# A change to a kernel

A Trainium2 kernel in Tile. Each change is traced through the code before it is run; then its result is given, and at the end why.

## The inputs

From the reference program:

~~~python
D_MODEL = 2048
BATCH = 1
SEQ = 256
DEPTH = 2
N_EVEN = (DEPTH + 1) // 2
N_ODD = DEPTH // 2
NORM_EPS = 1e-6
NEG_INF = -1e30
FORCE_SCORE = 1e30
TINY = 1e-30
D_A = D_MODEL
A_DK = 128
A_HEADS = D_A // 128
A_DV = D_A // A_HEADS
A_QK = A_HEADS * A_DK
A_CHUNK = 64
D_B = D_MODEL
B_HEADS = 16
B_DH = D_B // B_HEADS
B_KV = 4
B_HPG = B_HEADS // B_KV
B_KVW = B_KV * B_DH
CMP_LEN = 32
CMP_STRIDE = 16
SEL_LEN = 64
SEL_TOPK = 16
WIN = 512
WIN_QB = 128
SEL_QB = 32
D_RNN = 2560
RG_BLOCKS = 10
RG_BS = D_RNN // RG_BLOCKS
CONV_W = 4
RG_C = 8.0
EVEN_SIZES = (A_QK, A_QK, D_A, D_A, D_B, B_KVW, B_KVW, B_KVW, B_KVW, B_KVW, B_KVW, 3 * B_HEADS, D_B)
EVEN_IN = sum(EVEN_SIZES)
EVEN_SPLIT_AT = tuple(int(v) for v in np.cumsum(EVEN_SIZES)[:-1])
EVEN_MIX = D_A + D_B
kernel_name = "hybrid_hgrn2_nsa_rglru_trunk"
_first_inputs = setup_inputs
_narrow_inputs = setup_inputs
~~~

The reference program's inputs, by name, type and shape:

~~~text
x: float32 [1, 256, 2048]
norm_w: float32 [2, 2048]
final_norm_w: float32 [2048]
even_w_in: float32 [1, 2048, 15408]
even_w_out: float32 [1, 4096, 2048]
hgrn_lb_logits: float32 [1, 2048]
hgrn_norm_w: float32 [1, 2048]
cmp_pe_k: float32 [1, 32, 128]
cmp_w1_k: float32 [1, 4096, 128]
cmp_w2_k: float32 [1, 128, 128]
cmp_pe_v: float32 [1, 32, 128]
cmp_w1_v: float32 [1, 4096, 128]
cmp_w2_v: float32 [1, 128, 128]
odd_w_in: float32 [1, 2048, 5120]
odd_w_out: float32 [1, 2560, 2048]
rg_conv_w: float32 [1, 4, 2560]
rg_conv_b: float32 [1, 2560]
rg_w_a: float32 [1, 10, 256, 256]
rg_b_a: float32 [1, 2560]
rg_w_i: float32 [1, 10, 256, 256]
rg_b_i: float32 [1, 2560]
rg_lambda: float32 [1, 2560]
~~~

## The kernel

This version passes the check below.

~~~python
from contextlib import ExitStack, nullcontext
import numpy as np
import concourse.bass as bass
import concourse.tile as tile
from concourse import mybir
from concourse._compat import with_exitstack
F32 = mybir.dt.float32
F32R = mybir.dt.float32r
U8 = mybir.dt.uint8
AF = mybir.ActivationFunctionType
ALU = mybir.AluOpType
AX = mybir.AxisListType
PSUM = bass.MemoryType.PSUM
P = 128
T = 256
D = 2048
KT = D // P
UC = 256
KC = 4
EPS = 1e-6
WARM = 4
NEG = -1e30
TINY = 1e-30
HEADS = 16
SLOPES = [2.0 ** (-8.0 * (i + 1) / HEADS) for i in range(HEADS)]
SCALE = 128 ** -0.5
RNT = 20
AHEAD = 600
V_NW0, V_NW1, V_FW, V_LB, V_GAIN = 0, 16, 32, 48, 64
V_CW, V_CB, V_BA, V_BI, V_LAM = 80, 160, 180, 200, 220
V_PEK, V_PEV = 240, 272
NV = 304
C_ID, C_D0, C_D1, C_ROW, C_HEAD, NCONST = 0, 128, 400, 928, 929, 931
def shape_constants():
    c = np.zeros((P, NCONST), np.float32)
    i = np.arange(P)
    c[:, C_ID:C_ID + P] = np.eye(P)
    def follows(w, d):
        n = 4 if d else 2
        t = i[(i // w) % n >= max(d, 1)]
        return ((i[:, None] // (n * w) == t[None, :] // (n * w)) & (i[:, None] // w == t[None, :] // w - max(d, 1)))
    m = np.zeros((P, 4, 192), np.float32)
    m[:, 0, :64] = follows(1, 0)
    for r, w in ((1, 2), (2, 8)):
        m[:, r] = np.concatenate([follows(w, d) for d in (1, 2, 3)], axis=1)
    m[:, 3, :64] = follows(32, 0)
    ends = np.arange(16) * 16 + 31
    def dist(t, s):
        d = (t[:, None] - s[None, :]).astype(np.float32)
        return np.where(d >= 0, -d, np.float32(NEG))
    cmp0, cmp1 = dist(i, ends), dist(i + P, ends)
    cmp0[:, 15] = cmp1[:, 15] = NEG
    cmp0[:31] = 0.0
    near, far = dist(i, i), dist(i + P, i)
    c[:, C_D0:C_D0 + 272] = np.concatenate([cmp0, near, near], 1)
    c[:, C_D1:C_D1 + 528] = np.concatenate([cmp1, far, far, near, near], 1)
    c[:, C_ROW] = i >= 31
    for h in range(2):
        c[:, C_HEAD + h] = i // 16 % 2 == h
    return c, m
@with_exitstack
def trunk_kernel(ctx: ExitStack, tc: tile.TileContext, x, vecs, consts, blocks, w_in, w_vg, w_out,
                 w1, w2, o_in, o_gate, o_out, out):
    nc = tc.nc
    V, S, TE = nc.vector, nc.scalar, nc.tensor
    ctx.enter_context(tc.manual_schedule(engines={mybir.EngineType.PE}))
    cst = ctx.enter_context(tc.tile_pool(name="cst", bufs=1))
    raw = ctx.enter_context(tc.tile_pool(name="raw", bufs=4))
    spl = ctx.enter_context(tc.tile_pool(name="spl", bufs=3))
    acc = ctx.enter_context(tc.tile_pool(name="acc", bufs=2, space=PSUM))
    sd = ctx.enter_context(tc.tile_pool(name="sd", bufs=4, space=PSUM))
    def bank():
        return sd.tile([P, 512], F32, name="sb")
    vec = cst.tile([P, NV], F32, name="vec")
    con = cst.tile([P, NCONST], F32, name="con")
    w2_sb = cst.tile([P, 2, P], F32, name="w2_sb")
    hx = cst.tile([P, KT, 2, T], F32R, name="hx")
    rB = cst.tile([P, T], F32, name="rB")
    rT = cst.tile([P, 2], F32, name="rT")
    ssum = cst.tile([P, 2, T], F32, name="ssum")
    ones = cst.tile([P, P], F32, name="ones")
    eps = cst.tile([P, 1], F32, name="eps")
    V.memset(ones, 1.0)
    V.memset(eps, EPS)
    ident = con[:, C_ID:C_ID + P]
    def vcol(base, n=1):
        return vec[:, base:base + n]
    beside = []
    def start(chain):
        beside.append([chain, 0])
        advance(beside[-1])
    def advance(entry):
        try:
            entry[1] = next(entry[0])
        except StopIteration:
            beside.remove(entry)
    def tick():
        for entry in list(beside):
            entry[1] -= 1
            if entry[1] <= 0:
                advance(entry)
    def drain():
        while beside:
            tick()
    def split(dst_h, dst_l, src):
        S.copy(dst_h, src)
        V.tensor_tensor(dst_l, src, dst_h, op=ALU.subtract)
    def chunk(src, cols=KC * UC, pool=spl):
        r = raw.tile([P, KC * UC], F32, name="wr")
        nc.sync.dma_start(r[:, :cols] if len(src.shape) == 2 else
                          r[:, :cols].rearrange("p (k c) -> p k c", k=src.shape[1]), src)
        w = pool.tile([P, 2, KC * UC], F32R, name="w")
        with tc.high_priority(offset=AHEAD):
            split(w[:, 0, :cols], w[:, 1, :cols], r[:, :cols])
        return w
    def mm3(o, ah, al, bh, bl, start, stop):
        TE.matmul(o, ah, bh, start=start, stop=False, skip_group_check=True)
        TE.matmul(o, ah, bl, start=False, stop=False, skip_group_check=True)
        TE.matmul(o, al, bh, start=False, stop=stop, skip_group_check=True)
    def mm2(o, a, b, start, stop):
        TE.matmul(o, a[:, 0], b, start=start, stop=False, skip_group_check=True)
        TE.matmul(o[:, 0], a[:, 1], b[:, 0], start=False, stop=stop, skip_group_check=True)
    def unit_chunks(ps, srcs, act, cs, tok=False):
        last = len(srcs) - 1
        for c in cs:
            w = first_chunk.pop() if first_chunk else chunk(srcs[c])
            for n in range(2):
                for k in range(KC):
                    a = act(c * KC + k)
                    ns = slice(n * P, n * P + P)
                    wk = w[:, :, k * UC:(k + 1) * UC]
                    first, final = c == 0 and k == 0 and ps not in begun, c == last and k == KC - 1
                    if tok:
                        mm2(ps[:, n], a[:, :, ns], wk, first, final)
                    else:
                        mm2(ps[:, n], wk[:, :, ns], a, first, final)
            tick()
    def unit(srcs, act, tok=False):
        ps = acc.tile([P, 2, 2, T], F32, name="ps")
        unit_chunks(ps, srcs, act, range(len(srcs)), tok)
        return ps
    def two_units(srcs, act):
        pss = [acc.tile([P, 2, 2, T], F32, name="ps") for _ in srcs]
        n = len(srcs[0])
        for cs in (range(n - 1), (n - 1,)):
            for ps, s in zip(pss, srcs):
                unit_chunks(ps, s, act, cs)
        return pss
    def normed(dst, ps, pool, name="sg"):
        t = pool.tile([P, 2, T], F32, name=name)
        S.copy(t, ps[:, :, 1])
        V.tensor_tensor(dst, ps[:, :, 0], t, op=ALU.add)
        V.tensor_tensor(dst, dst, rB2(), op=ALU.mult)
    def normed_tok(dst, ps, pool, name="sg"):
        t = pool.tile([P, 2, UC], F32, name=name)
        for j in range(2):
            S.activation(t[:, j], ps[:, j, 1], AF.Copy, scale=rT[:, j:j + 1])
            V.scalar_tensor_tensor(dst[:, j], ps[:, j, 0], rT[:, j:j + 1], t[:, j], op0=ALU.mult, op1=ALU.add)
    def scaled_split(k, src, wcol):
        S.activation(hx[:, k, 0], src, AF.Copy, scale=wcol)
        V.scalar_tensor_tensor(hx[:, k, 1], src, wcol, hx[:, k, 0], op0=ALU.mult, op1=ALU.subtract)
    x_in = []
    def x_tile(pieces=1):
        c, n = len(x_in), KC // pieces
        xt = x0.tile([P, KC, T], F32, name="xt", bufs=4)
        x_in.append(xt)
        for i in range(0, KC, n):
            nc.sync.dma_start(xt[:, i:i + n], x[:, c * KC + i:c * KC + i + n])
            with tc.high_priority(offset=AHEAD):
                for j in range(i, i + n):
                    scaled_split(c * KC + j, xt[:, j], vcol(V_NW0 + c * KC + j))
            yield
    def begin(src, pieces):
        r = raw.tile([P, KC * UC], F32, name="wr")
        w = spl.tile([P, 2, KC * UC], F32R, name="w")
        n = KC * UC // pieces
        xs = x_tile(pieces)
        for i in range(pieces):
            cs = slice(i * n, (i + 1) * n)
            nc.sync.dma_start(r[:, cs], src[:, cs])
            with tc.high_priority(offset=AHEAD):
                split(w[:, 0, cs], w[:, 1, cs], r[:, cs])
            next(xs)
        first_chunk.append(w)
    first_chunk, begun = [], []
    def h_act(k):
        if k // KC >= len(x_in):
            next(x_tile())
        return hx[:, k]
    def unit_gate():
        ps = acc.tile([P, 2, 512], F32, name="ps")
        cols = UC + 48
        for k0 in range(0, KT, 3):
            n = min(3, KT - k0)
            w = chunk(w_vg[k0:k0 + n].rearrange("k p c -> p k c"), n * cols)
            for j in range(2):
                for k in range(n):
                    a = h_act(k0 + k)
                    ws = slice(k * cols, (k + 1) * cols)
                    ts = slice(j * P, (j + 1) * P)
                    mm3(ps[:, j, :cols], a[:, 0, ts], a[:, 1, ts], w[:, 0, ws], w[:, 1, ws],
                        k0 + k == 0, k0 + k == KT - 1)
            tick()
        return ps
    def even_unit(u, tok=False):
        u -= u > 46
        srcs = [w_in[u, c] for c in range(KT // KC)]
        return unit(srcs, h_act, tok)
    def rB2(n=2):
        return rB.unsqueeze(1).broadcast_to([P, n, T])
    def rms_scale(also_tokens):
        ps = bank()
        for i in range(1 if also_tokens else 2):
            TE.matmul(ps[:, :T], ones, ssum[:, i], start=(i == 0), stop=(also_tokens or i == 1))
        S.activation(rB, ps[:, :T], AF.Sqrt, bias=eps, scale=1.0 / D)
        V.reciprocal(rB, rB)
        if also_tokens:
            p2 = bank()
            for j in range(2):
                TE.matmul(p2[:, 2 * j:2 * j + 2], ssum[:, 0, j * P:(j + 1) * P], ones[:, 0:2],
                          start=(j == 0), stop=(j == 1), skip_group_check=True)
            S.activation(rT, p2.rearrange("p (a b) -> p a b", b=2)[:, 0:2, 0], AF.Sqrt, bias=eps, scale=1.0 / D)
            V.reciprocal(rT, rT)
    def layer_0_scale():
        part = x0.tile([P, 4, T], F32, name="part")
        for c, xt in enumerate(x_in):
            sq = x0.tile([P, KC, T], F32, name="sq", bufs=2)
            S.activation(sq, xt, AF.Square)
            V.tensor_reduce(part[:, c], sq.rearrange("p k t -> p t k"), axis=AX.X, op=ALU.add)
        V.tensor_tensor(part[:, 0:2], part[:, 0:2], part[:, 2:4], op=ALU.add)
        V.tensor_tensor(ssum[:, 0], part[:, 0], part[:, 1], op=ALU.add)
        yield 2
        rms_scale(True)
    nc.sync.dma_start(vec, vecs)
    tc.swap_default_side()
    yp = tc.alloc_tile_pool(name="yp", bufs=10)
    kv = tc.alloc_tile_pool(name="kv", bufs=1)
    tc.swap_default_side()
    x0 = tc.alloc_tile_pool(name="x0", bufs=1)
    def gated(pool, ps, name="tmp"):
        g = pool.tile([P, 2, T], F32, name=name)
        normed(g, ps, pool)
        s = pool.tile([P, 2, T], F32, name="sg")
        S.activation(s, g, AF.Tanh, scale=0.5)
        V.scalar_tensor_tensor(g, s, 1.0, g, op0=ALU.add, op1=ALU.mult)
        return g
    KH = kv.tile([P, 4, 528], F32R, name="KH")
    KL = kv.tile([P, 4, 528], F32R, name="KL")
    VH = kv.tile([P, 2, 2, 512], F32R, name="VH")
    VL = kv.tile([P, 2, 2, 512], F32R, name="VL")
    CV = kv.tile([96, 4, P], F32R, name="CV")
    gates = kv.tile([P, 2, 48], F32, name="gates")
    begin(w_in[40, 0], 2)
    kc_ps = [acc.tile([P, 2, 2, T], F32, name="ps") for _ in range(2)]
    zeros = cst.tile([P, 512], F32, name="zeros")
    V.memset(zeros, 0.0)
    for n in range(WARM):
        TE.matmul(kc_ps[n // 2][:, n % 2].rearrange("p a t -> p (a t)"), ones, zeros, start=True, stop=True,
                  skip_group_check=True)
    begun.extend(kc_ps)
    for c in range(KT // KC):
        for u in range(2):
            unit_chunks(kc_ps[u], [w_in[40 + u, i] for i in range(KT // KC)], h_act, (c,))
            if (c, u) == (2, 0):
                h_act(12)
        if c == 2:
            start(layer_0_scale())
    drain()
    x0.release()
    tc.swap_default_side()
    cm = tc.alloc_tile_pool(name="cm", bufs=2)
    nc.sync.dma_start(w2_sb, w2)
    kcs = []
    for which, vpe in ((0, V_PEK), (1, V_PEV)):
        kc = cm.tile([P, 66, 16], F32, name="kc")
        V.tensor_copy(kc[:, 64:66], vcol(vpe, 32).rearrange("p (a b) -> p a b", b=16))
        for u in range(2):
            ps = kc_ps[u] if which == 0 else even_unit(42 + u)
            normed(kc[:, 32 * u:32 * u + 32].rearrange("p (g m) b -> p g (m b)", g=2), ps, cm)
        kcs.append(kc)
    nc.sync.dma_start(con, consts)
    masks = cst.tile([P, 4, 192], U8, name="masks")
    lb = cst.tile([P, KT], F32, name="lb")
    lb1 = cst.tile([P, KT], F32, name="lb1")
    mk = cm.tile([P, 4, 192], F32, name="mk", bufs=1)
    nc.sync.dma_start(mk, blocks)
    V.tensor_copy(masks, mk)
    e = cm.tile([P, KT], F32, name="e", bufs=1)
    z = cm.tile([P, KT], F32, name="z", bufs=1)
    V.tensor_tensor(e, vcol(V_LB, 16), vcol(V_LB, 16), op=ALU.subtract)
    S.activation(e, e, AF.Exp)
    V.reciprocal(z, e)
    V.tensor_tensor(e, e, z, op=ALU.mult)
    V.tensor_tensor(lb, e, e, op=ALU.subtract)
    V.tensor_scalar(lb1, lb, -1.0, 1.0, op0=ALU.mult, op1=ALU.add)
    lam = vcol(V_LAM, RNT)
    ab = cm.tile([P, RNT], F32, name="ab", bufs=1)
    ex = cm.tile([P, RNT], F32, name="ex", bufs=1)
    zz = cm.tile([P, RNT], F32, name="zz", bufs=1)
    z2 = cm.tile([P, RNT], F32, name="z2", bufs=1)
    po = cm.tile([P, RNT], F32, name="po", bufs=1)
    cpos = cst.tile([P, RNT], F32, name="cpos")
    cneg = cst.tile([P, RNT], F32, name="cneg")
    V.tensor_scalar(ab, lam, -1.0, None, op0=ALU.mult)
    V.tensor_tensor(ab, ab, lam, op=ALU.max)
    S.activation(ex, ab, AF.Exp, scale=-1.0)
    V.tensor_scalar(z2, ex, 2.0, None, op0=ALU.add)
    V.reciprocal(z2, z2)
    V.tensor_tensor(zz, ex, z2, op=ALU.mult)
    V.tensor_tensor(z2, zz, zz, op=ALU.mult)
    V.memset(po, 1.0 / 19.0)
    for n in range(17, 0, -2):
        V.tensor_tensor(po, po, z2, op=ALU.mult)
        V.tensor_scalar(po, po, 1.0 / n, None, op0=ALU.add)
    V.tensor_tensor(po, po, zz, op=ALU.mult)
    V.tensor_scalar(ab, lam, -1.0, 0.0, op0=ALU.mult, op1=ALU.max)
    V.scalar_tensor_tensor(ab, po, 2.0, ab, op0=ALU.mult, op1=ALU.add)
    V.tensor_scalar(cpos, ab, 8.0, None, op0=ALU.mult)
    V.tensor_scalar(cneg, ab, -8.0, None, op0=ALU.mult)
    def compress(which, kc):
        pc = bank()
        for c in range(4):
            r = cm.tile([P, KC * UC], F32, name="w1", bufs=2)
            nc.sync.dma_start(r, w1[which, c])
            for i in range(8):
                b = 8 * c + i
                TE.matmul(pc[:, 66 * (b // 16):66 * (b // 16) + 66], r[:, i * P:(i + 1) * P], kc[:, :, b % 16],
                          start=(b == 0), stop=(b == 31), skip_group_check=True)
            yield 1
        ts = cm.tile([P, 2, 66], F32, name="cs", bufs=1)
        S.copy(ts, pc[:, :132].rearrange("p (a b) -> p a b", a=2))
        bias = cm.tile([P, 1], F32, name="cb", bufs=1)
        V.tensor_tensor(bias, ts[:, 0, 64:65], ts[:, 1, 65:66], op=ALU.add)
        hp = cm.tile([P, 4, 16], F32, name="hp", bufs=1)
        sg = cm.tile([P, 4, 16], F32, name="hs", bufs=1)
        V.memset(hp, 0.0)
        V.tensor_tensor(hp[:, :, 0:15], ts[:, 0, 0:64].rearrange("p (g m) -> p g m", g=4)[:, :, 0:15],
                        ts[:, 1, 0:64].rearrange("p (g m) -> p g m", g=4)[:, :, 1:16], op=ALU.add)
        V.tensor_scalar(hp[:, :, 0:15], hp[:, :, 0:15], bias, None, op0=ALU.add)
        S.activation(sg, hp, AF.Sigmoid)
        V.tensor_tensor(hp, hp, sg, op=ALU.mult)
        yield 2
        pc = bank()
        if which == 0:
            TE.matmul(pc[:, :64], w2_sb[:, 0], hp.rearrange("p g m -> p (g m)"), start=True, stop=True)
            cv = cm.tile([P, 4, 16], F32, name="cv", bufs=1)
            S.copy(cv, pc[:, :64].rearrange("p (g m) -> p g m", g=4))
            split(KH[:, :, 0:16], KL[:, :, 0:16], cv)
        else:
            hp6 = cm.tile([P, 4, 6, 16], F32, name="hp6", bufs=1)
            V.tensor_copy(hp6, hp.unsqueeze(2).broadcast_to([P, 4, 6, 16]))
            for g in range(4):
                TE.matmul(pc[:96, g * P:g * P + P], hp6[:, g].rearrange("p a m -> p (a m)"), w2_sb[:, 1],
                          start=(g == 0), stop=(g == 3), skip_group_check=True)
            cw = cm.tile([96, 4, P], F32, name="cw", bufs=1)
            S.copy(cw, pc[:96].rearrange("p (g d) -> p g d", g=4))
            S.copy(CV, cw)
            V.tensor_tensor(CV[64:96], cw[64:96], CV[64:96], op=ALU.subtract)
    start(compress(0, kcs[0]))
    for br, u0 in ((0, 44), (1, 48)):
        for u in range(2):
            ps = even_unit(u0 + u)
            t = cm.tile([P, 2, T], F32, name="tmp")
            normed(t, ps, cm)
            tv = t.rearrange("p g (b s) -> p g b s", b=2)
            def dst(k):
                return k[:, 2 * u:2 * u + 2, 16:528].rearrange("p g (b r s) -> p g b r s", b=2, r=2)[:, :, :, br]
            split(dst(KH), dst(KL), tv)
        if br == 0:
            start(compress(1, kcs[1]))
    for br, u0 in ((0, 46), (1, 50)):
        for u in range(2):
            t = cm.tile([P, 2, UC], F32, name="tmp")
            if br == 0 and u == 0:
                ps = unit_gate()
                for j in range(2):
                    S.activation(t[:, j], ps[:, j, :UC], AF.Copy, scale=rT[:, j:j + 1])
                    S.activation(gates[:, j], ps[:, j, UC:UC + 48], AF.Sigmoid, scale=rT[:, j:j + 1])
                V.tensor_scalar(gates, gates, 0.5, None, op0=ALU.mult)
            else:
                normed_tok(t, even_unit(u0 + u, tok=True), cm)
            split(VH[:, br, :, u * UC:(u + 1) * UC], VL[:, br, :, u * UC:(u + 1) * UC], t)
    drain()
    cm.release()
    at = tc.alloc_tile_pool(name="at", bufs=2)
    tc.swap_default_side()
    def attention(p, qh, ql):
        g = p // 2
        probs = []
        pc = at.tile([P, 2, 3, 2, 16], F32, name="pc")
        yield 2 + (p == 7)
        for j in range(2):
            nk = 272 if j == 0 else 528
            dd = con[:, C_D0:C_D0 + 272] if j == 0 else con[:, C_D1:C_D1 + 528]
            pr = at.tile([P, 2, nk], F32, name=f"pr{j}")
            mx = at.tile([P, 2, 3], F32, name="mx")
            zs = at.tile([P, 2, 3], F32, name="zs")
            def branch(h, br):
                return (pr[:, h, 0:16] if br == 0 else
                        pr[:, h, 16:nk].rearrange("p (b r s) -> p b r s", r=2, s=P)[:, :, br - 1])
            for h in range(2):
                qs = slice(j * P, (j + 1) * P)
                c0 = 0
                for wdt in ((272,) if j == 0 else (272, 256)):
                    ps = bank()
                    ks = slice(c0, c0 + wdt)
                    mm3(ps[:, :wdt], qh[:, h, qs], ql[:, h, qs], KH[:, g, ks], KL[:, g, ks], True, True)
                    V.scalar_tensor_tensor(pr[:, h, ks], dd[:, ks], SLOPES[2 * p + h] / SCALE, ps[:, :wdt],
                                           op0=ALU.mult, op1=ALU.add)
                    c0 += wdt
                V.tensor_reduce(mx[:, h, 1:3], pr[:, h, 16:nk].rearrange("p (b r s) -> p r b s", r=2, s=P),
                                axis=AX.XY, op=ALU.max)
                if j == 1 and h == 0:
                    yield 1
            V.tensor_reduce(mx[:, :, 0], pr[:, :, 0:16], axis=AX.X, op=ALU.max)
            V.tensor_scalar(mx, mx, -SCALE, None, op0=ALU.mult)
            for h in range(2):
                for br in range(3):
                    S.activation(branch(h, br), branch(h, br), AF.Exp, bias=mx[:, h, br:br + 1], scale=SCALE,
                                 accum_out=zs[:, h, br:br + 1])
            V.reciprocal(zs, zs)
            V.tensor_tensor(zs, zs, gates[:, j, 6 * p:6 * p + 6].rearrange("p (h b) -> p h b", h=2), op=ALU.mult)
            if j == 0:
                V.tensor_tensor(zs[:, :, 0], zs[:, :, 0],
                                con[:, C_ROW:C_ROW + 1].broadcast_to([P, 2]), op=ALU.mult)
            for h in range(2):
                V.tensor_scalar(pc[:, j, :, h], branch(h, 0).unsqueeze(1).broadcast_to([P, 3, 16]), zs[:, h, 0:1], None,
                                op0=ALU.mult)
                for br in range(1, 3):
                    V.tensor_scalar(branch(h, br), branch(h, br), zs[:, h, br:br + 1], None, op0=ALU.mult)
            probs.append(pr)
            yield 1 + j
        vs = slice(g * P, g * P + P)
        todo = []
        for j, pr in enumerate(probs):
            tiles = [(br, b) for br in range(2) for b in range(j + 1)]
            parts = []
            for b0 in range(0, len(tiles), 2):
                pt = bank()
                for i, (br, b) in enumerate(tiles[b0:b0 + 2]):
                    c0 = 16 + b * 256 + br * P
                    for h in range(2):
                        TE.transpose(pt[:, 256 * i + P * h:256 * i + P * h + P], pr[:, h, c0:c0 + P], ident)
                th = at.tile([P, 512], F32R, name="th")
                tl = at.tile([P, 512], F32R, name="tl")
                split(th, tl, pt)
                for i, (br, b) in enumerate(tiles[b0:b0 + 2]):
                    hs_ = slice(256 * i, 256 * i + 256)
                    parts.append((VH[:, br, b, vs], VL[:, br, b, vs], th[:, hs_], tl[:, hs_]))
            todo.append(parts)
            if j == 1:
                pt = bank()
                for i in range(2):
                    TE.transpose(pt[:96, i * P:i * P + P], pc[:, i].rearrange("p a h m -> p (a h m)"), ident)
                ct = at.tile([96, 2, 2, P], F32R, name="ct")
                for h in range(2):
                    src = pt[:96, 0:T].rearrange("p (j t) -> p j t", j=2)
                    hm = con[:96, C_HEAD + h:C_HEAD + h + 1]
                    S.activation(ct[:, :, h], src, AF.Copy, scale=hm)
                    V.scalar_tensor_tensor(ct[32:64, :, h], src[32:64], hm[32:64], ct[32:64, :, h],
                                           op0=ALU.mult, op1=ALU.subtract)
            yield 3 - j
        po = bank()
        for j, parts in enumerate(todo):
            for n, part in enumerate(parts):
                mm3(po[:, 256 * j:256 * j + 256], *part, j == 0 and n == 0, False)
            if j == 1:
                TE.matmul(po, CV[:, g], ct.rearrange("p j h t -> p (j h t)"), start=False, stop=True,
                          skip_group_check=True)
            yield 1
        y = at.tile([P, 2, T], F32, name="tmp")
        V.tensor_tensor(y.rearrange("p h (j t) -> p j h t", j=2), po.rearrange("p (j h t) -> p j h t", j=2, h=2),
                        sils[p].rearrange("p h (j t) -> p j h t", j=2), op=ALU.mult)
        yB.append(y_parts(y))
    def y_parts(y):
        yx = yp.tile([P, 2, 2, T], F32R, name="yx")
        split(yx[:, :, 0], yx[:, :, 1], y)
        return yx
    def hgrn_products(p):
        return (lambda: even_unit(8 + p)), (lambda: even_unit(p)), (lambda: even_unit(16 + p, tok=True))
    def query(p):
        ps = even_unit(32 + p)
        t = at.tile([P, 2, T], F32, name="tmp")
        normed(t, ps, at)
        qh = at.tile([P, 2, T], F32R, name="qh")
        ql = at.tile([P, 2, T], F32R, name="ql")
        split(qh, ql, t)
        start(attention(p, qh, ql))
    def gate(p):
        sils.append(gated(at, even_unit(52 + p), "sil"))
    yB, yA, sils = [], [], []
    for p in range(7):
        query(p)
        if p < 6:
            gate(p)
    query(7)
    gate(6)
    gate(7)
    first = list(hgrn_products(0))
    first[:2] = [lambda ps=f(): ps for f in first[:2]]
    drain()
    at.release()
    kv.release()
    tc.swap_default_side()
    X1 = tc.alloc_tile_pool(name="X1", bufs=1)
    tc.swap_default_side()
    x1 = X1.tile([P, KT, T], F32, name="x1")
    def y_act(ys):
        return lambda k: ys[k // 2][:, k % 2]
    def out_proj_b():
        for u in range(8):
            us = slice(2 * u, 2 * u + 2)
            xr = hg.tile([P, 2, T], F32, name="tmp")
            nc.sync.dma_start(xr, x[:, us])
            ps = unit([w_out[u, 4 + c] for c in range(4)], y_act(yB))
            V.tensor_tensor(x1[:, us], ps[:, :, 0], xr, op=ALU.add)
            V.tensor_tensor(x1[:, us], ps[:, :, 1], x1[:, us], op=ALU.add)
    hg = tc.alloc_tile_pool(name="hg", bufs=2)
    def hgrn_pair(p, ps_f, ps_q, ps_v):
        ps = ps_f()
        g = hg.tile([P, 2, T], F32, name="tmp")
        normed(g, ps, hg)
        f = hg.tile([P, 4, P], F32, name="f")
        k = hg.tile([P, 4, P], F32, name="k")
        f2 = f.rearrange("p (h j) t -> p h (j t)", h=2)
        k2 = k.rearrange("p (h j) t -> p h (j t)", h=2)
        S.activation(f2, g, AF.Sigmoid)
        S.activation(k2, g, AF.Sigmoid, scale=-1.0)
        for h in range(2):
            c = slice(2 * p + h, 2 * p + h + 1)
            V.tensor_scalar(f2[:, h], f2[:, h], lb1[:, c], lb[:, c], op0=ALU.mult, op1=ALU.add)
            V.tensor_scalar(k2[:, h], k2[:, h], lb1[:, c], None, op0=ALU.mult)
        V.tensor_scalar(f, f, TINY, None, op0=ALU.max)
        ps = ps_q()
        g = hg.tile([P, 2, T], F32, name="tmp")
        normed(g, ps, hg)
        s = hg.tile([P, 2, T], F32, name="sg")
        S.activation(s, g, AF.Sigmoid)
        q = hg.tile([P, 4, 192], F32, name="q")
        V.tensor_tensor(q[:, :, 0:P], g.rearrange("p h (j t) -> p (h j) t", t=P),
                        s.rearrange("p h (j t) -> p (h j) t", t=P), op=ALU.mult)
        v = hg.tile([P, 2, UC], F32, name="v")
        start(hgrn(p, q, f, k, v))
        normed_tok(v, ps_v(), hg)
    def hgrn(p, q, f, k, v):
        def halves(t, w):
            return t.rearrange("p j (n a w) -> p (j n) a w", a=2, w=w)
        qe = q[:, :, 0:P].rearrange("p j (n a) -> p j n a", a=2)
        fe = f.rearrange("p j (n a) -> p j n a", a=2)
        qo = q[:, :, P:192]
        qg = hg.tile([P, 4, P], F32, name="qg")
        kg = hg.tile([P, 4, P], F32, name="kg")
        qge = qg.rearrange("p j (n a) -> p j n a", a=2)
        kge = kg.rearrange("p j (n a) -> p j n a", a=2)
        ke = k.rearrange("p j (n a) -> p j n a", a=2)
        V.tensor_tensor(qo, qe[:, :, :, 1], fe[:, :, :, 1], op=ALU.mult)
        V.tensor_tensor(qge[:, :, :, 0], qe[:, :, :, 0], fe[:, :, :, 0], op=ALU.mult)
        V.tensor_tensor(qge[:, :, :, 1], qo, fe[:, :, :, 0], op=ALU.mult)
        V.tensor_tensor(kge[:, :, :, 0], ke[:, :, :, 0], fe[:, :, :, 1], op=ALU.mult)
        V.tensor_copy(kge[:, :, :, 1], ke[:, :, :, 1])
        gend = hg.tile([P, 4 * 64], F32, name="g2")
        V.tensor_tensor(gend.rearrange("p (j n) -> p j n", j=4), fe[:, :, :, 0], fe[:, :, :, 1], op=ALU.mult)
        att = hg.tile([P, 4, P], F32, name="att")
        yield 3
        odd = att.rearrange("p j (n a) -> p j n a", a=2)[:, :, :, 1]
        for b in range(2):
            ps = bank()
            for i in range(2):
                j = 2 * b + i
                TE.matmul(ps[:, 192 * i:192 * i + 192], k[:, j], q[:, j], start=(i == 0), stop=(i == 1),
                          skip_group_check=True)
            pv = ps[:, :384].rearrange("p (j c) -> p j c", j=2)
            V.tensor_tensor(att[:, 2 * b:2 * b + 2], pv[:, :, 0:P],
                            ident.unsqueeze(1).broadcast_to([P, 2, P]), op=ALU.mult)
            V.copy_predicated(odd[:, 2 * b:2 * b + 2], masks[:, 0, 0:64].unsqueeze(1).broadcast_to([P, 2, 64]),
                              pv[:, :, P:192])
        def grow(w, gend):
            nb = 4 * P // (2 * w)
            gp = gend.rearrange("p (n a) -> p n a", a=2)
            qv, kv_ = halves(qg, w), halves(kg, w)
            V.tensor_tensor(qv[:, :, 1], qv[:, :, 1], gp[:, :, 0:1].broadcast_to([P, nb, w]), op=ALU.mult)
            V.tensor_tensor(kv_[:, :, 0], kv_[:, :, 0], gp[:, :, 1:2].broadcast_to([P, nb, w]), op=ALU.mult)
            if w < 64:
                g2 = hg.tile([P, nb], F32, name=f"g{2 * w}", bufs=1)
                V.tensor_tensor(g2, gp[:, :, 0], gp[:, :, 1], op=ALU.mult)
                return g2
        for m, w in ((1, 2), (2, 8)):
            n = P // (4 * w)
            qx = hg.tile([P, 4, 192], F32, name="qx")
            x1_ = qx[:, :, 0:96].rearrange("p j (n c) -> p j n c", n=n)
            x2_ = qx[:, :, 96:160].rearrange("p j (n c) -> p j n c", n=n)
            x3_ = qx[:, :, 160:192].rearrange("p j (n c) -> p j n c", n=n)
            qv = qg.rearrange("p j (n c) -> p j n c", n=n)
            kv_ = kg.rearrange("p j (n c) -> p j n c", n=n)
            gv = gend.rearrange("p (j n a) -> p j n a", j=4, a=4)
            def q_(b):
                return qv[:, :, :, b * w:b * w + w]
            def k_(b):
                return kv_[:, :, :, b * w:b * w + w]
            def g_(b):
                return gv[:, :, :, b:b + 1].broadcast_to([P, 4, n, w])
            S.copy(x1_, qv[:, :, :, w:])
            V.tensor_tensor(x2_[:, :, :, 0:w], q_(2), g_(1), op=ALU.mult)
            V.tensor_tensor(x2_[:, :, :, w:], q_(3), g_(2), op=ALU.mult)
            V.tensor_tensor(x3_, x2_[:, :, :, w:], g_(1), op=ALU.mult)
            yield 1
            pss = []
            for h in range(2):
                ps = bank()
                for i in range(2):
                    TE.matmul(ps[:P - w, 192 * i:192 * i + 192], kg[:, 2 * h + i, 0:P - w], qx[:, 2 * h + i],
                              start=(i == 0), stop=(i == 1), skip_group_check=True)
                pss.append(ps)
            V.tensor_tensor(q_(1), q_(1), g_(0), op=ALU.mult)
            V.tensor_tensor(q_(2), x2_[:, :, :, 0:w], g_(0), op=ALU.mult)
            V.tensor_tensor(q_(3), x3_, g_(0), op=ALU.mult)
            g2 = hg.tile([P, 3, 4 * n], F32, name=f"g{w}")
            gf = gend.rearrange("p (n a) -> p n a", a=4)
            V.tensor_tensor(g2[:, 0], gf[:, :, 2], gf[:, :, 3], op=ALU.mult)
            V.tensor_tensor(g2[:, 1], gf[:, :, 1], g2[:, 0], op=ALU.mult)
            V.tensor_tensor(g2[:, 2], gf[:, :, 0], g2[:, 1], op=ALU.mult)
            V.tensor_tensor(k_(2), k_(2), g_(3), op=ALU.mult)
            for b in range(2):
                gb = g2[:, 1 - b].rearrange("p (j n) -> p j n", j=4).unsqueeze(3).broadcast_to([P, 4, n, w])
                V.tensor_tensor(k_(b), k_(b), gb, op=ALU.mult)
            gend = g2[:, 2]
            s1 = P - w
            for h in range(2):
                av = att[:s1, 2 * h:2 * h + 2].rearrange("p j (n c) -> p j n c", n=n)
                pv = pss[h][:s1, 0:384].rearrange("p (j c) -> p j c", j=2)
                c0 = 0
                for d in range(1, 4):
                    cols = 32 * (4 - d)
                    V.copy_predicated(av[:, :, :, d * w:],
                                      masks[:s1, m, c0:c0 + cols].rearrange("p (n c) -> p n c", n=n).unsqueeze(1)
                                      .broadcast_to([s1, 2, n, cols // n]),
                                      pv[:, :, c0:c0 + cols].rearrange("p j (n c) -> p j n c", n=n))
                    c0 += cols
            if w == 2:
                yield 1
        yield 1
        ps = bank()
        w = 32
        for j in range(4):
            TE.matmul(ps[:P - w, 64 * j:64 * j + 64], kg[:, j, 0:P - w],
                      qg[:, j].rearrange("p (n a w) -> p n a w", a=2, w=w)[:, :, 1],
                      start=(j == 0), stop=(j == 3), skip_group_check=True)
        gend = grow(w, gend)
        V.copy_predicated(att[:P - w].rearrange("p j (n a w) -> p j n a w", a=2, w=w)[:, :, :, 1],
                          masks[:P - w, 3, 0:64].rearrange("p (n w) -> p n w", w=w).unsqueeze(1)
                          .broadcast_to([P - w, 4, 2, w]),
                          ps[:P - w, 0:256].rearrange("p (j n w) -> p j n w", j=4, w=w))
        yield 1
        ps = bank()
        for j in range(4):
            TE.matmul(ps[:64, 64 * j:64 * j + 64], kg[:, j, 0:64], qg[:, j, 64:128],
                      start=(j == 0), stop=(j == 3), skip_group_check=True)
        S.copy(att[:64, :, 64:128], ps[:64, :256].rearrange("p (j c) -> p j c", j=4))
        grow(64, gend)
        yield 1
        ps = bank()
        for h in range(2):
            TE.matmul(ps[:, P * h:P * h + P], kg[:, 2 * h], qg[:, 2 * h + 1], start=(h == 0), stop=(h == 1),
                      skip_group_check=True)
        far = hg.tile([P, 2, P], F32, name="far", bufs=1)
        S.copy(far, ps[:, :256].rearrange("p (h c) -> p h c", h=2))
        yield 1
        po = bank()
        for h in range(2):
            vs = slice(h * P, h * P + P)
            o0 = po[:, 256 * h:256 * h + P]
            o1 = po[:, 256 * h + P:256 * h + 2 * P]
            TE.matmul(o0, att[:, 2 * h], v[:, 0, vs], start=(h == 0), stop=True, skip_group_check=True)
            TE.matmul(o1, att[:, 2 * h + 1], v[:, 1, vs], start=False, stop=False, skip_group_check=True)
            TE.matmul(o1, far[:, h], v[:, 0, vs], start=False, stop=True, skip_group_check=True)
        pov = po.rearrange("p (j d) -> p j d", d=P)
        o2 = hg.tile([P, 4, P], F32, name="wk")
        m = hg.tile([P, 4], F32, name="m")
        S.activation(o2, pov, AF.Square)
        V.tensor_reduce(m, o2, axis=AX.X, op=ALU.add)
        S.activation(m, m, AF.Sqrt, bias=eps, scale=1.0 / P)
        V.reciprocal(m, m)
        on = hg.tile([P, 4, P], F32, name="wk")
        V.tensor_tensor(on, pov, m.unsqueeze(2).broadcast_to([P, 4, P]), op=ALU.mult)
        yield 3
        pt = bank()
        for j in range(4):
            TE.transpose(pt[:, P * j:P * j + P], on[:, j], ident)
        ot = yp.tile([P, 2, T], F32, name="yx")
        for h in range(2):
            S.activation(ot[:, h], pt[:, T * h:T * h + T], AF.Copy, scale=vcol(V_GAIN + 2 * p + h))
        ots.append(ot)
    ots = []
    for p in range(8):
        hgrn_pair(p, *(first if p == 0 else hgrn_products(p)))
        if p == 1:
            out_proj_b()
    for p in range(8):
        g = gated(hg, even_unit(24 + p))
        V.scalar_tensor_tensor(g, g, 0.5, ots[p], op0=ALU.mult, op1=ALU.mult)
        yA.append(y_parts(g))
    hg.release()
    def add_squares(u, pool):
        s = pool.tile([P, 2, T], F32, name="sg")
        S.activation(ssum if u == 0 else s, x1[:, 2 * u:2 * u + 2], AF.Square)
        if u:
            V.tensor_tensor(ssum, ssum, s, op=ALU.add)
    at = tc.alloc_tile_pool(name="od", bufs=2)
    for u in range(8):
        ps = unit([w_out[u, c] for c in range(4)], y_act(yA))
        us = slice(2 * u, 2 * u + 2)
        for i in range(2):
            V.tensor_tensor(x1[:, us], ps[:, :, i], x1[:, us], op=ALU.add)
        for k in (2 * u, 2 * u + 1):
            scaled_split(k, x1[:, k], vcol(V_NW1 + k))
        add_squares(u, at)
    def layer_1_scale():
        yield 3
        rms_scale(False)
    start(layer_1_scale())
    hs = []
    def rg_block(n, ps):
        xp = at.tile([P, 2, T + 3], F32, name="xp")
        V.memset(xp[:, :, 0:3], 0.0)
        normed(xp[:, :, 3:], ps, at)
        xc = at.tile([P, 2, T], F32, name="xc")
        for i in range(2):
            c = 2 * n + i
            V.tensor_scalar(xc[:, i], xp[:, i, 3:], vcol(V_CW + 60 + c), vcol(V_CB + c), op0=ALU.mult, op1=ALU.add)
            for j in range(3):
                V.scalar_tensor_tensor(xc[:, i], xp[:, i, j:j + T], vcol(V_CW + 20 * j + c), xc[:, i],
                                       op0=ALU.mult, op1=ALU.add)
        ch = at.tile([P, 2, T], F32R, name="xch")
        cl = at.tile([P, 2, T], F32R, name="xcl")
        split(ch, cl, xc)
        w = chunk(o_gate[n], pool=at)
        yield 8
        r = at.tile([P, 2, T], F32, name="r")
        ig = at.tile([P, 2, T], F32, name="ig")
        for m, (dst, vb) in enumerate(((r, V_BA), (ig, V_BI))):
            pg = bank()
            for i in range(2):
                for k in range(2):
                    ws = slice(m * 512 + k * 256 + i * P, m * 512 + k * 256 + i * P + P)
                    mm3(pg[:, i * T:(i + 1) * T], w[:, 0, ws], w[:, 1, ws], ch[:, k], cl[:, k], i == 0 and k == 0, k == 1)
            for i in range(2):
                S.activation(dst[:, i], pg[:, i * T:(i + 1) * T], AF.Sigmoid, bias=vcol(vb + 2 * n + i))
        a = at.tile([P, 2, T], F32, name="a")
        for i in range(2):
            c = 2 * n + i
            S.activation(a[:, i], r[:, i], AF.Exp, scale=cneg[:, c:c + 1])
            S.activation(r[:, i], r[:, i], AF.Tanh, scale=cpos[:, c:c + 1])
        m = at.tile([P, 2, T], F32, name="m")
        S.activation(m, a, AF.Square)
        V.scalar_tensor_tensor(m, m, 1.0, r, op0=ALU.add, op1=ALU.mult)
        V.tensor_scalar(m, m, 0.0, None, op0=ALU.max)
        S.activation(m, m, AF.Sqrt)
        V.tensor_tensor(ig, ig, xc, op=ALU.mult)
        V.tensor_tensor(m, m, ig, op=ALU.mult)
        hr = at.tile([P, 2, T], F32, name="hr", bufs=4)
        for i in range(2):
            V.tensor_tensor_scan(hr[:, i], a[:, i], m[:, i], 0.0, op0=ALU.mult, op1=ALU.add)
        hs.append(hr)
    yO = []
    for m in range(12):
        if m < 10:
            start(rg_block(m, unit([o_in[m, c] for c in range(4)], h_act)))
        if m >= 2:
            n = m - 2
            g = gated(at, unit([o_in[10 + n, c] for c in range(4)], h_act))
            V.scalar_tensor_tensor(g, g, 0.5, hs[n], op0=ALU.mult, op1=ALU.mult)
            yO.append(y_parts(g))
    total = bank()
    def sum_squares(sq, first, final):
        TE.matmul(total[:, :T], ones, sq, start=first, stop=final)
    def all_but_last():
        V.tensor_tensor(ssum[:, 0], ssum[:, 0], ssum[:, 1], op=ALU.add)
        yield 2
        sum_squares(ssum[:, 0], True, False)
    for u in range(8):
        if u == 7:
            start(all_but_last())
        if u == 0:
            early = two_units([[o_out[v, c] for c in range(5)] for v in range(2)], y_act(yO))
        ps = early[u] if u < 2 else unit([o_out[u, c] for c in range(5)], y_act(yO))
        if u < 7:
            us = slice(2 * u, 2 * u + 2)
            for i in range(2):
                V.tensor_tensor(x1[:, us], ps[:, :, i], x1[:, us], op=ALU.add)
            add_squares(u, at)
        for n in range(2):
            k = 2 * u + n
            if u == 7:
                sq = at.tile([P, 2, T], F32, name="sg")
                for i in range(2):
                    V.tensor_tensor(x1[:, k], ps[:, n, i], x1[:, k], op=ALU.add)
                S.activation(sq[:, 0], x1[:, k], AF.Square)
                sum_squares(sq[:, 0], False, n == 1)
            V.tensor_scalar(x1[:, k], x1[:, k], vcol(V_FW + k), None, op0=ALU.mult)
    S.activation(rB, total[:, :T], AF.Sqrt, bias=eps, scale=1.0 / D)
    after = nullcontext()
    for j in range(2):
        ts = slice(j * P, (j + 1) * P)
        with after:
            V.reciprocal(rB[:, ts], rB[:, ts])
        for c in range(4):
            cs = slice(4 * c, 4 * c + 4)
            done = V.tensor_tensor(x1[:, cs, ts], x1[:, cs, ts], rB[:, ts].unsqueeze(1).broadcast_to([P, 4, P]),
                                   op=ALU.mult)
            nc.sync.dma_start(out[:, cs, ts], x1[:, cs, ts])
        after = tc.issue_after(done.ins)
    at.release()
    X1.release()
    yp.release()
def _units(w, kc=KC):
    k, c = w.shape
    w = w.reshape(k // (P * kc), kc, P, c // UC, UC)
    return np.ascontiguousarray(w.transpose(3, 0, 2, 1, 4)).reshape(c // UC, k // (P * kc), P, kc * UC)
def _cols(v):
    return np.asarray(v).reshape(-1, P).T
def layout(i):
    i = {k: np.asarray(v) for k, v in i.items()}
    wi = i["even_w_in"][0]
    consts, blocks = shape_constants()
    v0, g0 = 46 * UC, 52 * UC
    vecs = np.concatenate(
        [_cols(i["norm_w"][0]), _cols(i["norm_w"][1]), _cols(i["final_norm_w"]), _cols(i["hgrn_lb_logits"][0]),
         _cols(i["hgrn_norm_w"][0])] + [_cols(i["rg_conv_w"][0, j]) for j in range(4)] +
        [_cols(i["rg_conv_b"][0]), _cols(i["rg_b_a"][0]), _cols(i["rg_b_i"][0]), _cols(i["rg_lambda"][0]),
         i["cmp_pe_k"][0].T, i["cmp_pe_v"][0].T], axis=1)
    w1 = np.stack([i["cmp_w1_k"][0], i["cmp_w1_v"][0]]).reshape(2, 4, 8, P, P).transpose(0, 1, 3, 2, 4)
    gate = np.stack([i["rg_w_a"][0], i["rg_w_i"][0]], axis=1)
    gate = gate.reshape(10, 2, 2, P, 256).transpose(0, 3, 1, 2, 4).reshape(10, P, 1024)
    return {
        "x": i["x"][0].T.reshape(KT, P, T).transpose(1, 0, 2),
        "vecs": vecs,
        "consts": consts,
        "blocks": blocks,
        "w_in": _units(np.concatenate([wi[:, :v0], wi[:, v0 + UC:g0], wi[:, g0 + 48:]], axis=1)),
        "w_vg": np.concatenate([wi[:, v0:v0 + UC], wi[:, g0:g0 + 48]], axis=1).reshape(KT, P, UC + 48),
        "w_out": _units(i["even_w_out"][0]),
        "w1": w1.reshape(2, 4, P, 1024),
        "w2": np.stack([i["cmp_w2_k"][0], i["cmp_w2_v"][0]], axis=1),
        "o_in": _units(i["odd_w_in"][0]),
        "o_gate": gate,
        "o_out": _units(i["odd_w_out"][0]),
    }
def kernel(**inputs):
    import concourse.bacc as _bacc
    import concourse.tile as _tile
    from concourse import mybir as _mybir
    from concourse.bass_utils import run_bass_kernel_spmd as _run
    nc = _bacc.Bacc("TRN2", target_bir_lowering=False, num_devices=1)
    arrays, args = {}, []
    for name, a in layout(inputs).items():
        a = np.ascontiguousarray(a)
        arrays[f"in_{name}"] = a
        args.append(nc.dram_tensor(f"in_{name}", a.shape, _mybir.dt.from_np(a.dtype), kind="ExternalInput").ap())
    args.append(nc.dram_tensor("out_0", (P, KT, T), _mybir.dt.float32, kind="ExternalOutput").ap())
    with _tile.TileContext(nc) as tc:
        trunk_kernel(tc, *args)
    r = _run(nc, [arrays], core_ids=[0])
    got = np.asarray(r.results[0]["out_0"])
    return np.ascontiguousarray(got.transpose(1, 0, 2).reshape(D, T).T).reshape(1, T, D)
~~~

## The check

Each version is built for the chip and then run in the instruction-level simulator with its race detector on. The run must end, and the outputs must be finite and agree with the reference within bounds. A version can fail by a data race, a semaphore race, a deadlock, NaN or inf, wrong values, a read of memory that it has not written, or a refusal by the build. The simulator fills memory that was never written with NaN and refuses most reads of bytes that still belong to an earlier tile. Tile gives a tile its slot at its first write; tiles of one tag take their slots in the order in which the code first writes them, while other ready work may be reordered; a deadlock over slots is found when the kernel is built. The race detector takes semaphore waits and drains, with what follows from them, as order. Queue order serves between TensorE's matmuls and transposes, except in the row-tile case below; on another engine it does not order a compute instruction's write after an earlier compute instruction's read, whatever the distance. It also counts as data races, when nothing orders them, two engines on one PSUM bank and 32-partition quadrant, reads included; two matmuls from different row tiles of one tiling mode into one bank and quadrant; and two Pool instructions in which different Q7 cores both read or both write the same 16 partitions, the cores being counted from each operand's start partition. A wait on an engine's compute instruction covers its earlier compute instructions. Most reads of SBUF or PSUM bytes last written under another tensor's name are refused, padding included.

## Change 1, to the kernel above

~~~diff
--- before.py
+++ after.py
@@ -18,7 +18,7 @@
 UC = 256
 KC = 4
 EPS = 1e-6
-WARM = 4
+WARM = 10
 NEG = -1e30
 TINY = 1e-30
 HEADS = 16
@@ -250,12 +250,12 @@
     VL = kv.tile([P, 2, 2, 512], F32R, name="VL")
     CV = kv.tile([96, 4, P], F32R, name="CV")
     gates = kv.tile([P, 2, 48], F32, name="gates")
-    begin(w_in[40, 0], 2)
+    begin(w_in[40, 0], 4)
     kc_ps = [acc.tile([P, 2, 2, T], F32, name="ps") for _ in range(2)]
-    zeros = cst.tile([P, 512], F32, name="zeros")
+    zeros = cst.tile([P, 512], F32R, name="zeros")
     V.memset(zeros, 0.0)
     for n in range(WARM):
-        TE.matmul(kc_ps[n // 2][:, n % 2].rearrange("p a t -> p (a t)"), ones, zeros, start=True, stop=True,
+        TE.matmul(kc_ps[n // 2 % 2][:, n % 2].rearrange("p a t -> p (a t)"), zeros[:, :P], zeros, start=True, stop=True,
                   skip_group_check=True)
     begun.extend(kc_ps)
     for c in range(KT // KC):
~~~

### Trace

1. The hunks in order.
 - `WARM` goes from 4 to 10, which sets the number of warm-up matmuls into the two `ps` tiles of `acc`.
 - `begin(w_in[40, 0], 2)` becomes 4 pieces. It touches one `wr` slot, one `w` slot, one `xt` slot and `hx`.
 - `zeros` becomes F32R with the same bytes in `cst`. Its writer is still `V.memset(zeros, 0.0)`.
 - The warm-up matmul indexes `kc_ps[n // 2 % 2]` and takes `zeros[:, :P]` as its stationary operand in place of `ones`.

2. Does the index stay in a list of two? n=0,1 give tile 0, n=2,3 tile 1, n=4,5 tile 0, n=6,7 tile 1 and n=8,9 tile 0. The half is `n % 2`. Every `[P, 512]` fp32 output fills exactly one 2 KiB bank, so all four banks are covered and some are covered again. No index leaves the list.

3. Do repeated writes to a bank race? All are TensorE instructions over the full 128 rows. The Trainium skill says matmuls start and complete in program order, and no separate row tiles are involved. The PE stream is also under `manual_schedule`. Each write has `start=True`, so it clears the bank's bits, overwrites, and sets them again.

4. What does the first real product find there? `begun.extend(kc_ps)` makes `first` False for c=0, k=0, so `mm2` accumulates onto the warm-up result. Zeros times zeros is 0 in any fp32 form, and all 512 columns and 128 partitions have their bits set. The seed is therefore 0, as with `ones` times `zeros` before, and values do not move.

5. The four pieces in `begin`: n = 1024 // 4 = 256, so `cs` is 0:256, 256:512, 512:768 and 768:1024. `src` is `[P, 1024]`, so each DMA matches its destination. In `x_tile(4)`, n = 4 // 4 = 1 and i runs 0, 1, 2, 3. The first `next(xs)` allocates `xt`, appends it to `x_in` and loads `x[:, 0:1]`, then `scaled_split(0, ...)` writes `hx[:, 0]`. The last one does i=3 and `hx[:, 3]`. Four calls meet four yields, so no StopIteration arises.

6. Is anything read before its piece? The first `unit_chunks` pops `w` and reads columns 0:1024, all written by four splits. `h_act(0..3)` sees `len(x_in)` = 1, so no second tile is asked for. `h_act(4)` then takes the next one with pieces=1. The `wr` tag has four slots and `w` has three, each using one here, so no slot cycle appears. The `high_priority` block closes before each yield.

7. Is the matmul form legal? The stationary operand is F32R `[P, 128]` and the moving operand F32R `[P, 512]`, with 512 fp32 outputs in one bank. The existing `mm2` already pairs F32R with F32R over `[P, 2, 256]`, the same column count. Both operands share a dtype, and `zeros[:, :P]` lies in the written range. `ones` is still written, and `rms_scale` still reads it with F32.

8. Who writes `zeros`, and is that write legal? `V.memset(zeros, 0.0)` now has an F32R output. Everywhere else F32R tiles are filled by computing instructions: `S.copy(dst_h, src)`, `tensor_tensor` with subtract, `S.activation`, `scalar_tensor_tensor`. Each remaining memset goes to F32: `ones`, `eps`, `hp`, `po`, `xp[:, :, 0:3]`. A fill with an F32R output is thus a new instruction form in this kernel. The Trainium skill does not say whether a memset takes float32r; its page lists the fill as bf16, fp8 or uint32. float32r is a matmul reading of fp32 data, so a fill instruction may lack it as an output type and fail an operand check. No printed line closes this.

9. Ordering of that write: Tile tracks the tile, so all ten matmuls wait for the memset on VectorE. Nothing rewrites `zeros` in `cst`. Its size is 2 KiB per partition as before, so space does not change.

10. Weighing: indices, accumulation seed, piece loops, slots and ordering all close. The one open place is the F32R memset of step 8, which would be met at build time before anything runs. The forecast leans narrowly to a refusal by the build there. If the builder accepts that form, everything else should pass, with the accumulation onto warmed banks closed by `start=True` on zero products.

Verdict before the run: the build refuses it (chance of passing: 45 in 100).

### Result

The version was refused by the build.

~~~text
AssertionError: memset: ap has dtype dt.float32r, which MEMSET cannot write (the compiler back end fails NEFF generation with NCC_IXCG864, an ISA check); memset a float32 bitcast of the access pattern instead, ap.bitcast(dt.float32), which fills it with the constant's float32 bits (a float32r matmul truncates the low 12 mantissa bits of whatever the tile holds)
  line 861, in kernel: trunk_kernel(tc, *args)
  line 256, in trunk_kernel: V.memset(zeros, 0.0)
~~~

## Trying a fix

Step 8 found it: `V.memset(zeros, 0.0)`, line 256 of the message, got its float32r output from the retyped `zeros`, and MEMSET cannot write that dtype. The repair must fill the same bytes through a float32 bitcast; every other memset has an F32 target.

~~~diff
--- before.py
+++ after.py
@@ -254,5 +254,5 @@
     kc_ps = [acc.tile([P, 2, 2, T], F32, name="ps") for _ in range(2)]
     zeros = cst.tile([P, 512], F32R, name="zeros")
-    V.memset(zeros, 0.0)
+    V.memset(zeros[:, :].bitcast(F32), 0.0)
     for n in range(WARM):
         TE.matmul(kc_ps[n // 2 % 2][:, n % 2].rearrange("p a t -> p (a t)"), zeros[:, :P], zeros, start=True, stop=True,
~~~

The fill now has a float32 output over the same 512 columns, and zero has the same bits under either dtype. The matmuls keep their F32R operands, and size and slots stay. The remaining risk is that the bitcast view is tracked under another name, or that a later check of the F32R matmul with a `[P, 512]` moving operand was hidden. The message itself proposes this form, so a pass is likely. Chance of passing: 90 in 100.

The patched version passed the check.

The run confirms the cure for the check: the same bytes of `zeros` are filled through a float32 view, no order is added and nothing of the change is given up. Ten warm-up matmuls, the F32R operands and the four-piece `begin` passed together, none of them tested alone; the patched version was not run on a chip. No other memset needs mending.

## Why change 1 failed

The rule that decides the case comes from the builder's message: a memset may not have a float32r output access pattern, whatever constant it fills in. Before the change `zeros` was F32, so its memset was legal. The float32 view leaves the matmul operands as they were: 0.0 is all zero bits, so truncating low mantissa bits still leaves 0.

On a chip. The build refuses this version, so no program exists and nothing reaches a chip.

The trace in hindsight. Step 8 decided it: it asked who writes `zeros` under the new dtype and found that every other memset goes to F32. It rested partly on a guess, since no printed line before the run settled what memset accepts; the message does.

To carry over. When a tile's declared dtype changes, check every instruction that writes it against the new dtype, fills included; here a memset into a tile turned float32r needed a float32 bitcast of its access pattern.
